# A change to a kernel

A Trainium2 kernel in raw Bass. Each change is traced through the code before it is run; then its result is given, and at the end why.

## The inputs

From the reference program:

~~~python
D_MODEL = 1024
BATCH = 1
SEQ = 128
DEPTH = 2
DEC_BATCH = 1
DEC_SEQ = 256
PAST_LEN = 128
GRID_W = 64
MIX_WIDTH = D_MODEL
GM_HEADS = 4
GM_HEAD_DIM = 64
GM_WIDTH = GM_HEADS * GM_HEAD_DIM
CHUNK = 128
HY_WIDTH = MIX_WIDTH // 4
HY_ORDER = 2
HY_SHORT = 3
HY_EMB_DIM = 33
HY_FILTER_HIDDEN = 64
HY_DECAY_TARGET = 1e-2
HY_DECAY_PCT_SHORT = 0.3
HY_DECAY_PCT_LONG = 1.5
MLA_NOPE = 64
MLA_ROPE = 32
MLA_V = 64
MLA_WIDTH = MIX_WIDTH - GM_WIDTH - HY_WIDTH
MLA_HEADS = MLA_WIDTH // MLA_V
MLA_Q_LORA = D_MODEL // 4
MLA_KV_LORA = D_MODEL // 8
ROPE_THETA = 10000.0
Q_BLOCK = 128
SPLIT_SIZES = (GM_WIDTH, GM_WIDTH, 3 * HY_WIDTH, MLA_Q_LORA, MLA_KV_LORA, MLA_ROPE)
SPLIT_POINTS = tuple(int(s) for s in np.cumsum(SPLIT_SIZES)[:-1])
IN_COLS = sum(SPLIT_SIZES)
MOE_GROUPS = 4
MOE_EXPERTS_PER_GROUP = 8
MOE_N_EXPERTS = MOE_GROUPS * MOE_EXPERTS_PER_GROUP
MOE_TOP_K = 2
MOE_D_EXPERT = 256
ALPHA = (2.0 * DEPTH) ** 0.25
BETA = (8.0 * DEPTH) ** -0.25
LN_EPS = 1e-5
~~~

The reference program's inputs, by name, type and shape:

~~~text
x_prompt: float32 [1, 128, 1024]
x_sample: float32 [1, 256, 1024]
c: float32 [1, 1024]
cache_ckv: float32 [1, 2, 128, 128]
cache_kpe: float32 [1, 2, 128, 32]
c_ctx: float32 [1024]
ln_in_g: float32 [1024]
ln_in_b: float32 [1024]
w_mod: float32 [2, 1024, 6144]
b_mod: float32 [2, 6144]
w_in: float32 [2, 1024, 1696]
gm_ln_g: float32 [2, 256]
gm_ln_b: float32 [2, 256]
gm_ws: float32 [2, 4, 128, 128]
gm_bs: float32 [2, 4, 128]
hy_conv_w: float32 [2, 3, 768]
hy_conv_b: float32 [2, 768]
hy_f_w1: float32 [2, 33, 64]
hy_f_b1: float32 [2, 64]
hy_f_w2: float32 [2, 64, 64]
hy_f_b2: float32 [2, 64]
hy_f_w3: float32 [2, 64, 1024]
hy_f_freq: float32 [2, 2, 64]
hy_bias: float32 [2, 2, 256]
mla_gq: float32 [2, 256]
mla_gkv: float32 [2, 128]
mla_wuq: float32 [2, 256, 768]
mla_wukv: float32 [2, 128, 1024]
w_out: float32 [2, 1024, 1024]
ln1_g: float32 [2, 1024]
ln1_b: float32 [2, 1024]
ln2_g: float32 [2, 1024]
ln2_b: float32 [2, 1024]
moe_w_gr: float32 [2, 1024, 4]
moe_b_gr: float32 [2, 4]
moe_w_er: float32 [2, 1024, 4, 8]
moe_b_er: float32 [2, 4, 8]
moe_w_gate: float32 [2, 32, 1024, 256]
moe_w_up: float32 [2, 32, 1024, 256]
moe_w_down: float32 [2, 32, 256, 1024]
~~~

## The kernel

This version passes the check below. Parts that the changes do not touch are left out, as marked.

~~~python
from contextlib import ExitStack
import math
import numpy as np
import concourse.bass as bass
from concourse import mybir
F32 = mybir.dt.float32
F32R = mybir.dt.float32r
I32 = mybir.dt.int32
ACT = mybir.ActivationFunctionType
ALU = mybir.AluOpType
AX = mybir.AxisListType
P = 128
D = 1024
K8 = D // P
DEPTH = 2
TT = 3
TOK = TT * P
# ... lines 18 to 20 left out
HEADS = 8
QK = 96
ROPE = 32
CH = 256
FH = 64
EMB = 33
MLA_COLS = 416
GROUPS = 4
EPG = 8
# ... lines 30 to 34 left out
MOD_CHUNKS = 6 * D // 256
MOD_GROUP = 8
MOD_GROUPS = DEPTH * MOD_CHUNKS // MOD_GROUP
IN_CHUNKS = ((0, 256), (256, 256), (512, 256), (768, 256), (1024, 256), (1280, 144), (1424, 136), (1560, 136))
OUT_CHUNKS = 4
MOE_CHUNKS = GROUPS * EPG * 3
ALPHA = (2.0 * DEPTH) ** 0.25
LN_EPS = 1e-5
RMS_EPS = 1e-6
QK_SCALE = 1.0 / math.sqrt(QK)
SMALL_LOADS = 6
MAGIC = 1.5 * 2.0 ** 23
TWO_PI_HI = 6.28125
TWO_PI_LO = 2.0 * math.pi - 6.28125
PI_SAFE = 3.1415925
BIG = 1.0e30
C_ID, C_TRI, C_ONE, C_IOTA = 0, 128, 256, 384
# ... lines 52 to 56 left out
DFT_COLS = 2560
A_U = 4 * D
A_MLA = A_U + 2304
A_UTOK = A_MLA + TT * MLA_COLS
A_DFT = A_UTOK + TT * CH
ARENA = 2 * D + 2 * SPLIT * CHUNK
# ... lines 63 to 80 stand in the diff
    h=3, hT_raw=8, hT=8, uv=3, hy=3, mla=3,
    zc=6, gm_var=1, gm_std=1, vh=1, s_raw=2, a=1, aT_raw=2, aT=2,
    rms_ss=1, rms_var=1, rms_std=1, mla_n=1, wuq_sw=1, latT_raw=4, latT=4,
# ... lines 84 to 95 left out
PAIR = 2 * EPG
# ... lines 97 to 99 left out
def build(nc, a, outs):
    ctx = ExitStack()
    def sb(name, shape, dt=F32):
        return ctx.enter_context(nc.sbuf_tensor(name, shape, dt))
    def sem(name):
        return ctx.enter_context(nc.semaphore(name))
    ps = [ctx.enter_context(nc.psum_tensor(f"bank{i}", [P, 512], F32)) for i in range(8)]
# ... lines 107 to 109 left out
    act_t = sb("act_t", [P, K8, TOK])
# ... lines 111 to 116 left out
    region_k_at = nc.sbuf_base - 4 * 4096
    region_s = sb("region_s", [P, TT * D])
    region_q = sb("region_q", [P, HEADS * TOK])
    region_q_at = nc.sbuf_base - 4 * HEADS * TOK
    region_v = sb("region_v", [P, 2048])
    region_v_at = nc.sbuf_base - 4 * 2048
    region_u = arena[:, A_U:A_U + 2304]
    mla = arena[:, A_MLA:A_MLA + TT * MLA_COLS].rearrange("p (t n) -> p t n", t=TT)
    utok = arena[:, A_UTOK:A_UTOK + TT * CH].rearrange("p (t n) -> p t n", t=TT)
# ... lines 126 to 133 stand in the diff
    rows = sb("rows", [P, 932])
    cols = sb("cols", [P, 32])
    fw = sb("fw", [FH, DEPTH, 132])
    st = sb("st", [P, 128])
    xi = sb("xi", [P, 4], I32)
# ... lines 139 to 141 left out
    w_hi = nc.alloc_sbuf_tensor_at("w_hi", [P, SPLIT, CHUNK], F32R, offset=arena_at + 4 * 2 * D)
    w_lo = nc.alloc_sbuf_tensor_at("w_lo", [P, SPLIT, CHUNK], F32R, offset=arena_at + 4 * (2 * D + SPLIT * CHUNK))
    x_hi = nc.alloc_sbuf_tensor_at("x_hi", [P, 2, K8, P], F32R, offset=region_k_at)
    x_lo = nc.alloc_sbuf_tensor_at("x_lo", [P, 2, K8, P], F32R, offset=region_k_at + 4 * 2 * K8 * P)
# ... lines 146 to 151 stand in the diff
    zc = region_a[:, 0:6 * TOK].rearrange("p (c t) -> p c t", c=6)
    kT = region_k[:].rearrange("p (h t) -> p h t", h=HEADS)
    v_sb = region_v[:].rearrange("p (k n) -> p k n", k=4)
    spec = region_s[:].rearrange("p (b c n) -> p b c n", b=3, c=2)
    hy = region_q[:, 0:6 * 387].rearrange("p (c t) -> p c t", c=6)
    qT = region_q[:].rearrange("p (h t) -> p h t", h=HEADS)
# ... lines 158 to 168 left out
    f_arg = region_u[0:FH, 0:384]
    f_n = region_u[0:FH, 384:768]
    hid1 = region_u[0:FH, 768:1152]
    hid2 = (region_u[0:FH, 1152:1536], ropeT[0:FH].rearrange("p c n -> p (c n)")[:, 0:TOK])
    zT = region_u[0:EMB, 1536:1920]
    rows_by_half = [r.rearrange("p (a d) -> p a d", a=3) for r in (act_t[:].rearrange("p k t -> p (k t)"), region_s[:])]
    next_lat_shift = wukv[:]
    spare = arena[:, 0:4 * D]
    cqT = spare[:, 2048:2816].rearrange("p (c t) -> p c t", c=2)
    ckvT = spare[:, 2816:3328]
    kpeb = spare[:, 3328:3712].rearrange("p (t n) -> p t n", t=4)
# ... lines 180 to 188 stand in the diff
    wslot = region_q[:, 2944:2960].rearrange("p (v n) -> p v n", n=8)
    ident = cst[:, C_ID:C_ID + P]
    tri = cst[:, C_TRI:C_TRI + P]
# ... lines 192 to 194 left out
    for name in ("x_in", "cond_in", "mlp_in", "taps_in", "cT", "mod_zero", "bmod_in", "mod_sum", "mod_out", "mod0_out",
                 "ln_var", "ln_std", "ln_scale", "normed", "pool_step", "x0", "chunk_done", "small_in", "cache_in",
# ... lines 197 to 202 left out
    e_extra = [{n: sem(f"x{l}_" + n) for n in MOE_NAMES} for l in range(DEPTH)]
    moe_full = [sem(f"moe_full{i}") for i in range(RING)]
    x_full = [[sem(f"x{l}_full{i}") for i in range(RING)] for l in range(DEPTH)]
    def at(name, l, i=None):
        return l * PER[name] + (PER[name] if i is None else i)
    mod_dram = nc.dram_tensor("mod_rows", (DEPTH, 2, 6 * D), F32, kind="Internal").ap()
# ... lines 209 to 212 left out
    def store_group(engine, g, done="mod_out"):
        engine.wait_ge(s["mod_sum"], g + 1)
        for c in range(2):
            dst = mod_rows(g // 3, c, g % 3 * 2, 2).rearrange("a b j n -> (a j) b n")
            src = mod_sums[c:P:32, g * 512:(g + 1) * 512]
            engine.dma_start(dst, src.rearrange("p (b n) -> p b n", n=64)).then_inc(s[done], 16)
# ... lines 219 to 222 left out
    def fuse_rows(engine, link, three, shift_lat, tmp):
        for scale, shift in ((three[:, 1, :], three[:, 0, :]), (three[:, 2, :], shift_lat)):
            link(engine.tensor_scalar(scale, scale, 1.0, None, ALU.add))
            link(engine.tensor_tensor(tmp, scale, lnr[:, 1, :], ALU.mult))
            link(engine.tensor_tensor(shift, shift, tmp, ALU.add))
            link(engine.tensor_tensor(scale, scale, lnr[:, 0, :], ALU.mult))
    block = ctx.enter_context(nc.Block())
    @block.sync
    def _(sp):
        sp.dma_start(fw[:], a["fw"].rearrange("l p n -> p l n")).then_inc(s["mlp_in"], 16)
        sp.dma_start(zT, a["z_t"]).then_inc(s["mlp_in"], 16)
        sp.dma_start(craw[:, 0, :], a["c_ctx"].rearrange("(p k) -> p k", k=K8)).then_inc(s["cond_in"], 16)
        sp.dma_start(craw[:, 1, :], a["c"].rearrange("a (p k) -> p (a k)", k=K8)).then_inc(s["cond_in"], 16)
        def slot(n, cols, k):
            return ring[:, n % RING, 0:cols * k].rearrange("p (k n) -> p k n", k=k)
        for l in range(DEPTH):
# ... lines 239 to 242 left out
            for n in range(first, n1):
                kind, g, c = STREAM[n]
                if kind == "mod":
                    i = g * MOD_GROUP + c
                    wm = a["w_mod"][i // MOD_CHUNKS].rearrange("(p k) n -> p k n", k=K8)
                    dst, src = slot(n, 256, K8), wm[:, :, i % MOD_CHUNKS * 256:(i % MOD_CHUNKS + 1) * 256]
                elif kind == "in":
                    c0, width = IN_CHUNKS[c]
                    dst, src = slot(n, width, K8), wi[:, :, c0:c0 + width]
                else:
                    dst, src = slot(n, D, 2), wo[:, 2 * c:2 * c + 2, :]
                if n - RING >= first:
                    sp.wait_ge(s["chunk_done"], n - RING + 1)
                sp.dma_start(dst, src).then_inc(ring_full[n % RING], 16)
# ... lines 257 to 260 left out
            with sp.Fori(0, GROUPS // 2) as it:
                for i, (kind, e) in enumerate(order(PAIR)):
                    sp.wait_ge(e_main["lo"], it * (3 * PAIR) + (l * MOE_CHUNKS + i + 1))
                    sp.dma_start(ring[:, i % RING, :], expert(kind, it * PAIR + e)).then_inc(moe_full[i % RING], 16)
            sp.wait_ge(s["regs"], at("regs", l))
            extra = sp.value_load(xi[0:1, 0:1], min_val=0, max_val=EXTRA)
            def extra_loads(i):
                g = sp.value_load(xi[0:1, 1 + i:2 + i], min_val=0, max_val=GROUPS - 1)
                for j, (kind, e) in enumerate(order(EPG)):
                    if i == 0 and j < RING:
                        sp.wait_ge(e_main["lo"], (l + 1) * MOE_CHUNKS + j + 1)
                    sp.wait_ge(e_extra[l]["lo"], i * EPG * 3 + j + 1)
                    sp.dma_start(ring[:, j % RING, :], expert(kind, g * EPG + e)).then_inc(x_full[l][j % RING], 16)
            with sp.If(extra >= 1):
                extra_loads(0)
                with sp.If(extra >= 2):
                    extra_loads(1)
                    sp.wait_ge(e_extra[l]["lo"], RING + 2 * EPG * 3)
                sp.wait_ge(e_extra[l]["lo"], RING + EPG * 3)
# ... lines 280 to 282 left out
    def _(pool):
# ... lines 284 to 288 left out
        def link(ins):
            steps[0] += 1
            ins.then_inc(s["pool_step"], 1)
            pool.wait_ge(s["pool_step"], steps[0])
        def affine(t, done):
            link(pool.tensor_tensor(x[:, t, :], x[:, t, :], lnr[:, 0, :], ALU.mult))
            pool.tensor_tensor(x[:, t, :], x[:, t, :], lnr[:, 1, :], ALU.add).then_inc(s[done], 1)
        def mod_row(dst, l, c, i):
            src = mod_dram[l, c:c + 1, i * D:(i + 1) * D]
            return pool.dma_start(dst, src.to_broadcast([P, D]))
        def half_rows(l, half):
            for i, (c, what) in enumerate(((0, 0), (0, 1), (1, 1))):
                mod_row(rows_by_half[half][:, i, :], l, c, 3 * half + what).then_inc(s["mod12_in"], 16)
        for l in range(DEPTH):
# ... lines 303 to 306 left out
            def load_taps():
                pool.dma_start(w3, a["hy_f_w3"][l]).then_inc(s["taps_in"], 16)
                pool.dma_start(decay, a["decay"]).then_inc(s["taps_in"], 16)
                pool.dma_start(dft, a["dft"]).then_inc(s["taps_in"], 16)
            if l == 0:
                load_taps()
                pool.wait_ge(s["mod0_out"], 16 * MOD_OUTS)
                mod_row(next_lat_shift, l, 1, 0).then_inc(s["mod12_in"], 16)
                half_rows(l, 0)
            small = s["small_in"]
# ... lines 317 to 323 stand in the diff
                load_taps()
                for t in range(TT):
                    pool.wait_ge(s["h"], at("h", l, t + 1))
                    affine(t, "x2")
            pool.wait_ge(s["h"], at("h", l))
            pool.dma_start(wukv[:], a["mla_wukv"][l]).then_inc(small, 16)
            pool.dma_start(cckv, a["cache_ckv"][0, l]).then_inc(s["cache_in"], 16)
            if l == 0:
                pool.wait_ge(s["x0"], TT)
            else:
                pool.wait_ge(s["x2"], at("x2", l - 1))
            row(lnr[:, 0, :], a["ln1_g"][l]).then_inc(s["ln_in"], 16)
            row(lnr[:, 1, :], a["ln1_b"][l]).then_inc(s["ln_in"], 16)
            pool.dma_start(kpeb[:, 3, 64:96], a["cache_kpe"][0, l]).then_inc(s["cache_in"], 16)
            if l == 0:
                store_group(pool, 1)
# ... lines 340 to 364 left out
            if l + 1 < DEPTH:
                pool.wait_ge(s["lg_raw"], at("lg_raw", l))
                half_rows(l + 1, 0)
# ... lines 368 to 374 stand in the diff
            pool.dma_start(dst, x[:, t, :]).then_inc(s["y_out"], 16)
        pool.wait_ge(s["state_out"], 16 * 2 * DEPTH)
        pool.wait_ge(s["y_out"], 16 * TT)
    @block.tensor
    def _(pe):
        def filter_hidden(l, i):
# ... lines 381 to 393 stand in the diff
                              start=True, stop=True).then_inc(s["filt_raw"], 1)
        def filter_spectra(l):
# ... lines 396 to 407 stand in the diff
            n = PLACE[kind, l, c]
            pe.wait_ge(ring_full[n % RING], 16 * (n // RING + 1))
            return ring[:, n % RING, :]
# ... lines 411 to 417 stand in the diff
                        mm = pe.matmul(ps[MOD_BANK[g]][32 * j:32 * j + 32, c * 64:c * 64 + 64], cT[:, k, :],
                                       w[:, k, j * 64:j * 64 + 64], start=(k == 0), stop=(k == K8 - 1),
                                       tile_position=(0, 32 * j), skip_group_check=True)
                mm.then_inc(s["chunk_done"], 1)
# ... lines 422 to 454 stand in the diff
                    for k in range(K8):
# ... lines 456 to 468 stand in the diff
                for k in range(K8):
                    mm = pe.matmul(ps[3 + c % 4][:, 0:TOK], w[:, k, c % 2 * P:c % 2 * P + P], act_t[:, k, :],
                                   start=(k == 0), stop=(k == K8 - 1))
                if c % 2 == 1:
                    mm.then_inc(s["chunk_done"], 1)
            if l == 0:
                mod_sums_of(3)
            pe.wait_ge(s["uv"], at("uv", l))
            for c, (c0, n) in enumerate(IN_CHUNKS[5:]):
# ... lines 478 to 493 left out
            pe.wait_ge(s["hy"], at("hy", l))
            for c in range(2):
                for t in range(TT):
                    mm = pe.transpose(ps[3 + c][:, t * P:(t + 1) * P], uv[:, t, c * P:(c + 1) * P], ident)
                mm.then_inc(s["aT_raw"], 1)
            pe.wait_ge(s["mla_n"], at("mla_n", l))
            pe.wait_ge(s["cache_in"], 32 * (l + 1))
            for c in range(2):
                for t in range(TT):
                    mm = pe.transpose(ps[(6, 2)[c]][:, t * P:(t + 1) * P], mla[:, t, c * P:(c + 1) * P], ident)
                mm.then_inc(s["latT_raw"], 1)
            for t in range(4):
                mm = pe.transpose(ps[0][:, t * P:(t + 1) * P], mla[:, t, 256:384] if t < TT else cckv, ident)
            mm.then_inc(s["latT_raw"], 1)
            for t in range(4):
                mm = pe.transpose(ps[5][0:QK, t * P:(t + 1) * P], kpeb[:, t, :], ident)
            mm.then_inc(s["latT_raw"], 1)
            if l == 0:
                mod_sums_of(4, range(3, MOD_GROUP))
# ... lines 513 to 546 left out
            pe.wait_ge(s["wuq_sw"], at("wuq_sw", l))
# ... lines 548 to 560 left out
            pe.wait_ge(s["mod_sum"], MOD_GROUPS)
# ... lines 562 to 663 left out
            def run(experts, slot0, e, chunk0, v0, loop, tokens_in, g0=None):
                q0 = v0 * EPG
                ex_by, v_by = loop * PAIR, loop * 2
# ... lines 667 to 671 left out
                def gate_up(ex, kind):
                    j = ex % 2
                    if kind == "G":
                        if q0 > 0 or ex >= 2:
                            pe.wait_ge(e["hid"], ex_by + (q0 + ex - 1))
                        if ex % EPG == 0:
                            sem_in, value, by = tokens_in(ex // EPG)
# ... lines 679 to 687 left out
                def turn(ex):
                    pe.wait_ge(e["hid"], ex_by + (q0 + ex + 1))
                    if q0 > 0 or ex >= 1:
                        pe.wait_ge(e["hd_lo"], ex_by + (q0 + ex))
                    for k in range(2):
                        mm = pe.transpose(ps[2][:, k * P:(k + 1) * P], hd[:, ex % 2, k:FF:2], ident)
                    mm.then_inc(e["hd_raw"], 1)
                def down(ex):
                    first, last = ex % EPG == 0, ex % EPG == EPG - 1
# ... lines 697 to 703 stand in the diff
                                mm = pe.matmul(ps[4 + half][:, :], hs[:, ex % 2, k * P:(k + 1) * P],
                                               ws[:, k, half * 512:(half + 1) * 512],
                                               start=(first and k == 0 and i == 0), stop=(last and k == 1 and i == 2),
# ... lines 707 to 718 stand in the diff
                for ex in range(1, experts):
                    gate_up(ex, "G")
# ... lines 721 to 761 left out
    def _(act):
# ... lines 763 to 767 left out
        act.wait_ge(s["mod_zero"], 1)
        for l in range(DEPTH):
            bview = a["b_mod"][l].rearrange("(b j n) -> j b n", j=4, n=64)
            for c in range(2):
                act.dma_start(mod_sums[c:P:32, l * 1536:(l + 1) * 1536].rearrange("p (b n) -> p b n", n=64),
                              bview).then_inc(s["bmod_in"], 16)
# ... lines 774 to 776 left out
        def filter_hidden(l, i):
            act.wait_ge(s["sin_in"], at("sin_in", l, i + 1))
            act.activation(hid1 if i == 0 else hid2[l], f_arg, ACT.Sin).then_inc(s["hid"], 1)
        def norm(base, t):
            act.wait_ge(s["ln_var"], base + t + 1)
            act.activation(st[:, 64 + t:65 + t], st[:, 60 + t:61 + t], ACT.Sqrt).then_inc(s["ln_std"], 1)
# ... lines 783 to 807 stand in the diff
                act.activation(hy[:, c, 1:1 + P], bank[:, 0:P], ACT.Copy)
                mm = act.activation(hy[:, c, 2 + P:2 + TOK], bank[:, P:TOK], ACT.Copy)
                if c % 2 == 1:
                    mm.then_inc(s["hy"], 1)
            act.wait_ge(s["chunk_done"], last_chunk("in", l, 7))
            for t in range(TT):
                act.activation(mla[:, t, :], ps[t][:, 0:MLA_COLS], ACT.Copy).then_inc(s["mla"], 1)
# ... lines 815 to 824 left out
            for c in range(2):
                act.wait_ge(s["aT_raw"], at("aT_raw", l, c + 1))
                act.activation(act_t[:, c, :], ps[3 + c][:, 0:TOK], ACT.Copy).then_inc(s["aT"], 1)
            for c in range(2):
                act.wait_ge(s["latT_raw"], at("latT_raw", l, c + 1))
                act.activation(cqT[:, c, :], ps[(6, 2)[c]][:, 0:TOK], ACT.Copy).then_inc(s["latT"], 1)
            act.wait_ge(s["latT_raw"], at("latT_raw", l, 3))
            act.activation(ckvT, ps[0][:, :], ACT.Copy).then_inc(s["latT"], 1)
# ... lines 833 to 836 left out
            for o in range(2):
                act.wait_ge(s["ut_raw"], at("ut_raw", l, 2 * o + 1))
                act.activation(utok[:, 0:2, :].rearrange("p t n -> p (t n)"), ps[0][:, :], ACT.Copy).then_inc(s["ut"], 1)
                act.wait_ge(s["ut_raw"], at("ut_raw", l, 2 * o + 2))
                act.activation(utok[:, 2, :], ps[1][:, 0:256], ACT.Copy).then_inc(s["ut"], 1)
            for hh in range(HEADS):
# ... lines 843 to 845 left out
                act.activation(qT[0:64, hh, P:TOK], ps[b][0:64, P:TOK], ACT.Copy).then_inc(s["q_nope"], 1)
            for g in range(4):
                act.wait_ge(s["k_raw"], at("k_raw", l, g + 1))
                act.activation(kT[0:64, 2 * g, :], ps[4 + 2 * (g % 2)][0:64, :], ACT.Copy)
                act.activation(kT[0:64, 2 * g + 1, :], ps[5 + 2 * (g % 2)][0:64, :], ACT.Copy).then_inc(s["kT"], 1)
            for t in range(4):
                act.wait_ge(s["v_raw"], at("v_raw", l, t + 1))
                act.activation(v_sb[:, t, :], ps[t][:, :], ACT.Copy).then_inc(s["v"], 1)
# ... lines 854 to 886 left out
            def gathered(e, half, slot, g, loop=0):
                act.wait_ge(e["x_raw"], loop * 4 + (2 * g + half + 1))
                act.activation(x_hi[:, slot, 4 * half:4 * half + 4, :],
                               ps[3][:, :].rearrange("p (k n) -> p k n", k=4), ACT.Copy).then_inc(e["x_hi"], 1)
            def picked(e, slot, g, loop=0):
                act.wait_ge(e["picked"], loop * 2 + (g + 1))
                act.activation(selT[:, slot, :, :], ps[7][:, 0:384].rearrange("p (t n) -> p t n", t=TT), ACT.Copy)
                act.activation(wslot[:, slot, :], ps[7][:, 384:392], ACT.Copy).then_inc(e["rest"], 1)
            def run(experts, e, full, full0, chunk0, v0, loop, g0=None):
                q0 = v0 * EPG
                ex_by, v_by, c_by = loop * PAIR, loop * 2, loop * (3 * PAIR)
                def high(c):
                    act.wait_ge(full[c % RING], loop * (16 * 3 * PAIR // RING) + 16 * (full0 + c // RING + 1))
                    act.wait_ge(e["done"], c_by + (chunk0 + c + 1))
                    act.activation(w_hi[:, c % SPLIT, :], ring[:, c % RING, :], ACT.Copy).then_inc(e["hi"], 1)
                for c in range(SPLIT):
                    high(c)
                for c, (kind, ex) in enumerate(order(experts)):
                    if kind == "G" and ex > 0 or (kind, ex) == ("D", experts - 1):
                        turned = ex - 1 if kind == "G" else ex
                        act.wait_ge(e["hd_raw"], ex_by + (q0 + turned + 1))
                        act.activation(hd_hi[:, turned % 2, :], ps[2][:, 0:FF], ACT.Copy).then_inc(e["hd_hi"], 1)
                    if kind == "U":
                        act.wait_ge(e["done"], c_by + (SPLIT + chunk0 + c + 1))
                        if q0 > 0 or ex >= 2:
                            act.wait_ge(e["hid"], ex_by + (q0 + ex - 1))
# ... lines 913 to 918 left out
                                picked(e, 1 - nth, g0 + 1 + nth, loop)
                    if kind == "D" and ex % EPG == EPG - 1:
                        act.wait_ge(e["done"], c_by + (SPLIT + chunk0 + c + 1))
# ... lines 922 to 928 stand in the diff
            g0 = l * GATHERS
            for half in range(2):
                gathered(e_main, half, 0, g0)
            picked(e_main, 0, g0)
            act.wait_ge(s["mod0_out"], 16 * MOD_OUTS)
# ... lines 934 to 951 left out
    def _(dve):
        steps = [0]
        def link(ins):
            steps[0] += 1
            ins.then_inc(s["dve_step"], 1)
            dve.wait_ge(s["dve_step"], steps[0])
        def norm_stats(t):
            xt, lnst = x[:, t, :], st[:, 80 + 14 * t:94 + 14 * t]
            dve.bn_stats(lnst[:, 0:6], xt[:, 0:512])
            link(dve.bn_stats(lnst[:, 6:12], xt[:, 512:1024]))
            link(dve.bn_aggr(lnst[:, 12:14], lnst[:, 0:12]))
            dve.tensor_scalar(st[:, 60 + t:61 + t], lnst[:, 13:14], LN_EPS, None, ALU.add).then_inc(s["ln_var"], 1)
        def norm_scale(base, t):
            dve.wait_ge(s["ln_std"], base + t + 1)
            rstd = st[:, 124 + t:125 + t]
            link(dve.reciprocal(rstd, st[:, 64 + t:65 + t]))
            dve.tensor_scalar(st[:, 76 + t:77 + t], st[:, 92 + 14 * t:93 + 14 * t], -1.0, rstd, ALU.mult, ALU.mult)\
                .then_inc(s["ln_scale"], 1)
        def affine(base, t, done):
            dve.wait_ge(s["normed"], base + t + 1)
            link(dve.tensor_tensor(x[:, t, :], x[:, t, :], lnr[:, 0, :], ALU.mult))
            dve.tensor_tensor(x[:, t, :], x[:, t, :], lnr[:, 1, :], ALU.add).then_inc(s[done], 1)
        def modulated(half, t, done, base=None):
# ... lines 975 to 985 left out
        dve.memset(mod_sums, 0.0).then_inc(s["mod_zero"], 1)
# ... lines 987 to 992 left out
        def filter_hidden(l, i):
            if i == 0:
                dve.wait_ge(s["filt_in"], at("filt_in", l))
                if l > 0:
# ... lines 997 to 1003 stand in the diff
            link(dve.scalar_tensor_tensor(f_arg, f_n, -TWO_PI_HI, f_arg, ALU.mult, ALU.add))
            link(dve.scalar_tensor_tensor(f_arg, f_n, -TWO_PI_LO, f_arg, ALU.mult, ALU.add))
            dve.tensor_scalar(f_arg, f_arg, PI_SAFE, -PI_SAFE, ALU.min, ALU.max).then_inc(s["sin_in"], 1)
        def filter_taps(l):
            dve.wait_ge(s["taps_in"], 48 * (l + 1))
            for t in range(TT):
                for o in range(2):
                    dve.wait_ge(s["filt_raw"], at("filt_raw", l, 2 * t + o + 1))
                    raw = ps[2 * t + o]
                    dve.tensor_tensor(f_tmp[:, 0:CH], raw[:, 0:CH], decay[:, t, :], ALU.mult)
                    link(dve.scalar_tensor_tensor(f_tmp[:, CH:2 * CH], raw[:, CH:2 * CH], cst[:, C_MASK + t:C_MASK + t + 1],
                                                  decay[:, t, :], ALU.mult, ALU.mult))
                    dve.tensor_tensor(f_sum[:, t, o * CH:(o + 1) * CH], f_tmp[:, 0:CH], f_tmp[:, CH:2 * CH], ALU.add)
                    last = dve.tensor_tensor(f_dif[:, t, o * CH:(o + 1) * CH], f_tmp[:, 0:CH], f_tmp[:, CH:2 * CH],
                                             ALU.subtract)
                    if o == 0:
                        link(last)
# ... lines 1021 to 1026 stand in the diff
                sw = wuq_sw[:, c, :].rearrange("p (h n) -> p h n", n=ROPE)
                dve.tensor_copy(sw[:, :, 0:ROPE:2], pe_cols[:, :, 65:QK:2])
                last = dve.tensor_copy(sw[:, :, 1:ROPE:2], pe_cols[:, :, 64:QK:2])
            last.then_inc(s["wuq_sw"], 1)
            for col in (0, 1 + P, 2 + TOK):
                link(dve.memset(hy[:, :, col:col + 1], 0.0))
        dve.wait_ge(s["mlp_in"], 32)
# ... lines 1034 to 1053 stand in the diff
                dve.wait_ge(s["mod12_in"], 64)
# ... lines 1055 to 1065 stand in the diff
            sq4 = utok.rearrange("p t (h d) -> p t h d", h=4)
            def per_head(c):
                return st[:, c:c + 12].rearrange("p (t h) -> p t h", t=TT)
# ... lines 1069 to 1071 left out
            link(dve.tensor_tensor(vh4, v4, per_head(0).unsqueeze(3).to_broadcast([P, TT, 4, GW]), ALU.subtract))
# ... lines 1073 to 1101 left out
            dve.tensor_tensor(kpeb[:, 1:3, 64:96], kpeb[:, 1:3, 64:96], turn, ALU.add).then_inc(s["mla_n"], 1)
            for hh in range(4):
# ... lines 1104 to 1107 left out
                last = dve.scalar_tensor_tensor(u, mixed, bs_c[:, hh:hh + 1], u, ALU.add, ALU.mult)
            last.then_inc(s["a"], 1)
            dve.wait_ge(s["hT_raw"], at("hT_raw", l))
            for c in range(6):
                dve.wait_ge(s["hy"], at("hy", l, c // 2 + 1))
                for o, i, n in ((0, 0, P), (P, P + 1, LAT)):
                    link(dve.tensor_scalar(zc[:, c, o:o + n], hy[:, c, i + 1:i + 1 + n], cw[:, 1, c:c + 1],
                                           cw[:, 3, c:c + 1], ALU.mult, ALU.add))
                    link(dve.scalar_tensor_tensor(zc[:, c, o:o + n], hy[:, c, i:i + n], cw[:, 0, c:c + 1],
                                                  zc[:, c, o:o + n], ALU.mult, ALU.add))
                    last = dve.scalar_tensor_tensor(zc[:, c, o:o + n], hy[:, c, i + 2:i + 2 + n], cw[:, 2, c:c + 1],
                                                    zc[:, c, o:o + n], ALU.mult, ALU.add)
                last.then_inc(s["zc"], 1)
            dve.wait_ge(s["zc"], at("zc", l))
            if l == 0:
                add_group(4)
            for o in range(2):
                for b in range(3):
                    dve.wait_ge(s["uf_raw"], at("uf_raw", l, 3 * o + b + 1))
                    uc, us = ps[2 + b][:, 0:CH], ps[2 + b][:, CH:2 * CH]
                    hc, hs = spec[:, b, 0, o * CH:(o + 1) * CH], spec[:, b, 1, o * CH:(o + 1) * CH]
                    for part, (f, g, op) in enumerate(((hc, hs, ALU.subtract), (hs, hc, ALU.add))):
                        dve.tensor_tensor(ytmp[:, 0:CH], uc, f, ALU.mult)
                        link(dve.tensor_tensor(ytmp[:, CH:2 * CH], us, g, ALU.mult))
                        last = dve.tensor_tensor(yfre[:, b, part, :], ytmp[:, 0:CH], ytmp[:, CH:2 * CH], op)
                        if part == 0:
                            link(last)
                    last.then_inc(s["yf"], 1)
# ... lines 1136 to 1154 left out
            for hh in range(HEADS):
# ... lines 1156 to 1163 left out
                for i, (o, n) in enumerate(((0, 384), (384, P), (512, 384))):
                    last = dve.tensor_scalar(probs[:, o:o + n], probs[:, o:o + n], st[:, 42 + i:43 + i], None, ALU.mult)
                last.then_inc(s["pn"], 1)
# ... lines 1167 to 1172 left out
            for t in range(TT):
# ... lines 1174 to 1177 left out
                for half in range(2):
                    cols = slice(half * 512, (half + 1) * 512)
                    last = dve.tensor_tensor(h[:, t, cols], ps[2 * t + half][:, :], gates[:, min(t, 1), cols], ALU.mult)
# ... lines 1181 to 1204 left out
            for t in range(TT):
                last = dve.tensor_tensor(prod[:, t], logits[:, t, 4:36].rearrange("p (g e) -> p g e", g=4),
# ... lines 1207 to 1214 left out
            dve.tensor_tensor(rt[:, 292:295], rt[:, 416:419], rt[:, 340:343], ALU.subtract).then_inc(s["lg_sh"], 1)
# ... lines 1216 to 1253 left out
            def pick(v, e, loop=0):
                for t in range(TT):
                    who = tgt[:, t, bass.ds(loop * 2 + v, 1)]
                    last = dve.tensor_scalar(sel[:, t, :], iota, who, None, ALU.is_equal)
                last.then_inc(e["sel"], 1)
# ... lines 1259 to 1264 left out
            def run(experts, slot0, e, chunk0, v0, loop, rest_in, g0=None):
                q0 = v0 * EPG
                ex_by, v_by, c_by = loop * PAIR, loop * 2, loop * (3 * PAIR)
                def low(c):
                    dve.wait_ge(e["hi"], c_by + (chunk0 + c + 1))
                    dve.tensor_tensor(w_lo[:, c % SPLIT, :], ring[:, c % RING, :], w_hi[:, c % SPLIT, :].bitcast(F32),
                                      ALU.subtract).then_inc(e["lo"], 1)
                def summed(visit, t):
                    dve.wait_ge(e["sct"], v_by * TT + (TT * (v0 + visit) + t + 1))
                    for half in range(2):
                        dst = moe[:, t, half * 512:(half + 1) * 512]
                        last = dve.tensor_tensor(dst, dst, ps[6 + half][:, :], ALU.add)
                    last.then_inc(e["acc"], 1)
                for c in range(SPLIT):
                    low(c)
                for c, (kind, ex) in enumerate(order(experts)):
                    if kind == "G" and ex > 0 or (kind, ex) == ("D", experts - 1):
                        turned = ex - 1 if kind == "G" else ex
                        dve.wait_ge(e["hd_hi"], ex_by + (q0 + turned + 1))
                        dve.tensor_tensor(hd_lo[:, turned % 2, :], ps[2][:, 0:FF],
                                          hd_hi[:, turned % 2, :].bitcast(F32), ALU.subtract).then_inc(e["hd_lo"], 1)
                    if kind == "U":
                        if ex % EPG == 0:
                            sem_in, value, by = rest_in(ex // EPG)
# ... lines 1289 to 1293 left out
                        dve.scalar_tensor_tensor(hd[:, ex % 2, :], ps[ex % 2][:, FF:2 * FF],
                                                 wslot[:, sl, ex % EPG:ex % EPG + 1], sg[:, ex % 2, :],
                                                 ALU.mult, ALU.mult).then_inc(e["hid"], 1)
                        if experts == PAIR:
# ... lines 1298 to 1300 left out
                            if ex in SCATTER:
                                summed(0, SCATTER[ex])
                            if ex in (1, 8):
# ... lines 1304 to 1309 stand in the diff
                    summed(experts // EPG - 1, t)
            g0 = l * GATHERS
            pick(0, e_main)
# ... lines 1313 to 1315 left out
            with dve.Fori(0, GROUPS // 2) as it:
                run(PAIR, 0, e_main, l * MOE_CHUNKS, l * GROUPS, it, lambda visit: (e_main["rest"], g0 + visit + 1, 2), g0)
# ... lines 1318 to 1353 left out
def packed(w):
# ... lines 1355 to 1364 left out
    return dict(
        rows=np.concatenate([flat(n) for n in ("gm_ln_g", "gm_ln_b", "mla_gq", "mla_gkv", "moe_b_gr", "moe_b_er")], 1),
        cols=np.concatenate(columns, 2),
        fw=np.concatenate([w1, np.asarray(w["hy_f_w2"]), np.asarray(w["hy_f_b1"])[:, :, None],
# ... lines 1369 to 1372 left out
def tables():
# ... lines 1374 to 1395 left out
    dft = np.zeros((P, DFT_COLS))
# ... lines 1397 to 1430 left out
~~~

## The check

Each version is built for the chip and then run in the instruction-level simulator with its race detector on. The run must end, and the outputs must be finite and agree with the reference within bounds. A version can fail by a data race, a semaphore race, a deadlock, NaN or inf, wrong values, a read of memory that it has not written, or a refusal by the build. The simulator fills memory that was never written with NaN and refuses most reads of bytes that still belong to an earlier tile. The race detector takes semaphore waits and drains, with what follows from them, as order. Queue order serves between TensorE's matmuls and transposes, except in the row-tile case below; on another engine it does not order a compute instruction's write after an earlier compute instruction's read, whatever the distance. It also counts as data races, when nothing orders them, two engines on one PSUM bank and 32-partition quadrant, reads included; two matmuls from different row tiles of one tiling mode into one bank and quadrant; and two Pool instructions in which different Q7 cores both read or both write the same 16 partitions, the cores being counted from each operand's start partition. A wait on an engine's compute instruction covers its earlier compute instructions. Most reads of SBUF or PSUM bytes last written under another tensor's name are refused, padding included.

## Change 1, to the kernel above

~~~diff
--- before.py
+++ after.py
@@ -63,18 +63,19 @@
 A_CT = A_DFT + DFT_COLS
 assert A_CT + 34 * K8 <= ARENA - MOD_GROUPS * 512
 def stream():
-    def mod(*groups):
-        return [("mod", g, i) for g in groups for i in range(MOD_GROUP)]
+    def mod(*groups, chunks=range(MOD_GROUP)):
+        return [("mod", g, i) for g in groups for i in chunks]
     def w_in(l, *chunks):
         return [("in", l, c) for c in chunks]
     out = [[("out", l, c) for c in range(OUT_CHUNKS)] for l in range(DEPTH)]
-    return (mod(0, 1) + w_in(0, 0, 1) + mod(2) + w_in(0, 2, 3, 4) + mod(3) + w_in(0, 5, 6, 7) + mod(4, 5) + out[0]
+    return (mod(0) + mod(1, chunks=range(4)) + w_in(0, 0, 1) + mod(1, chunks=range(4, MOD_GROUP)) + mod(2)
+            + w_in(0, 2, 3, 4) + mod(3) + w_in(0, 5, 6, 7) + mod(4, 5) + out[0]
             + w_in(1, *range(len(IN_CHUNKS))) + out[1])
 STREAM = stream()
 PLACE = {chunk: n for n, chunk in enumerate(STREAM)}
-SPEC_BANKS = ((6, 7), (4, 5), (6, 7))
-HT_BANKS = (6, 7, 6, 7, 0, 6, 1, 7)
-MOD_BANK = (7, 6, 7, 7, 7, 7)
+SPEC_BANKS = (((0, 1), (2, 3), (4, 5)), ((6, 7), (4, 5), (6, 7)))
+HT_BANKS = ((6, 0, 1, 2, 3, 4, 5, 6), (6, 7, 6, 7, 0, 6, 1, 7))
+MOD_BANK = (6, 7, 7, 7, 7, 7)
 MOD_OUTS = 2
 PER = dict(
     filt_in=1, hid_in=1, sin_in=2, hid=2, filt_raw=6, filt_eo=3, spec_raw=3, spec=3,
@@ -126,8 +127,10 @@
     dft = arena[:, A_DFT:A_DFT + DFT_COLS]
     cst = sb("cst", [P, C_END])
     ropeT = sb("ropeT", [QK, 2, LAT])
-    wuq = sb("wuq", [P, 2, HEADS * QK])
-    wuq_sw = sb("wuq_sw", [P, 2, HEADS * ROPE])
+    region_w = sb("region_w", [P, 2048])
+    region_w_at = nc.sbuf_base - 4 * 2048
+    wuq = region_w[:, 0:2 * HEADS * QK].rearrange("p (c n) -> p c n", c=2)
+    wuq_sw = region_w[:, 2 * HEADS * QK:2048].rearrange("p (c n) -> p c n", c=2)
     wukv = sb("wukv", [P, HEADS * 128])
     wsT = sb("wsT", [P, 4, P])
     wr = sb("wr", [P, K8, 36])
@@ -146,6 +149,9 @@
     hd_hi = nc.alloc_sbuf_tensor_at("hd_hi", [P, 2, FF], F32R, offset=region_v_at + 4 * 768)
     hd_lo = nc.alloc_sbuf_tensor_at("hd_lo", [P, 2, FF], F32R, offset=region_q_at + 4 * 2432)
     mod_sums = arena[:, ARENA - MOD_GROUPS * 512:ARENA]
+    y_hi = nc.alloc_sbuf_tensor_at("y_hi", [P, D], F32R, offset=region_q_at + 4 * 384)
+    y_lo = nc.alloc_sbuf_tensor_at("y_lo", [P, D], F32R, offset=region_w_at + 4 * D)
+    selT = nc.alloc_sbuf_tensor_at("selT", [P, 2, TT, P], F32R, offset=region_v_at)
     cT = arena[:, A_CT:A_CT + 32 * K8].rearrange("p (k n) -> p k n", k=K8)
     craw = arena[:, A_CT + 32 * K8:A_CT + 34 * K8].rearrange("p (c k) -> p c k", c=2)
     h = region_a[:].rearrange("p (t d) -> p t d", t=TT)
@@ -180,9 +186,7 @@
     cckv = spare[:, 3712:3840]
     qtmp = spare[:, 3840:4096]
     moe = region_s[:].rearrange("p (t d) -> p t d", t=TT)
-    selT = region_v[:, 0:768].rearrange("p (v t n) -> p v t n", v=2, t=TT)
     sel = region_q[:, 0:384].rearrange("p (t n) -> p t n", t=TT)
-    y_sb = region_q[:, 384:1408]
     sg = region_q[:, 1408:1920].rearrange("p (b n) -> p b n", b=2)
     hd = region_q[:, 1920:2432].rearrange("p (b n) -> p b n", b=2)
     rt = region_v[:, 1536:2048]
@@ -317,7 +321,7 @@
             row(rows[:], a["rows"][l]).then_inc(small, 16)
             pool.dma_start(cols[:], a["cols"][l]).then_inc(small, 16)
             pool.dma_start(wsT[:].rearrange("p h q -> p (h q)"), a["gm_ws_t"][l]).then_inc(small, 16)
-            pool.dma_start(wuq[:], a["mla_wuq"][l].rearrange("(c p) n -> p c n", p=P)).then_inc(small, 16)
+            pool.dma_start(wuq, a["mla_wuq"][l].rearrange("(c p) n -> p c n", p=P)).then_inc(small, 16)
             pool.dma_start(wr[:].rearrange("p k n -> p (k n)"), a["w_router"][l]).then_inc(small, 16)
             if l > 0:
                 pool.wait_ge(s["ln_var"], norms(l - 1, 2, 1))
@@ -368,7 +372,7 @@
                 mod_row(next_lat_shift, l + 1, 1, 0).then_inc(s["mod12_in"], 16)
                 pool.wait_ge(s["mod12_in"], 64 * (2 * l + 3))
                 pool.wait_ge(s["ln_in"], 32 * (2 * l + 3))
-                fuse_rows(pool, link, rows_by_half[0], next_lat_shift, wuq[:].rearrange("p c n -> p (c n)")[:, 0:D])
+                fuse_rows(pool, link, rows_by_half[0], next_lat_shift, region_w[:, 0:D])
         for t in range(TT):
             pool.wait_ge(s["x2"], at("x2", DEPTH - 1, t + 1))
             dst = outs[0][0] if t == 0 else outs[1][0, (t - 1) * P:t * P]
@@ -381,13 +385,13 @@
             if i == 0:
                 if l > 0:
                     pe.wait_ge(s["sin_in"], at("sin_in", l - 1))
-                pe.matmul(ps[0][0:FH, 0:TOK], fw[0:EMB, l, 0:64], zT, start=True, stop=True).then_inc(s["filt_in"], 1)
+                pe.matmul(ps[7][0:FH, 0:TOK], fw[0:EMB, l, 0:64], zT, start=True, stop=True).then_inc(s["filt_in"], 1)
             else:
                 pe.wait_ge(s["hid"], at("hid", l, 1))
-                pe.matmul(ps[1][0:FH, 0:TOK], fw[:, l, 64:128], hid1, start=True, stop=True).then_inc(s["hid_in"], 1)
+                pe.matmul(ps[7][0:FH, 0:TOK], fw[:, l, 64:128], hid1, start=True, stop=True).then_inc(s["hid_in"], 1)
         def filter_taps(l):
             pe.wait_ge(s["taps_in"], 48 * (l + 1))
-            pe.wait_ge(s["hid"], at("hid", DEPTH - 1))
+            pe.wait_ge(s["hid"], at("hid", l))
             for t in range(TT):
                 for o in range(2):
                     pe.matmul(ps[2 * t + o][:, :], hid2[l][:, t * P:(t + 1) * P], w3[:, o * 512:(o + 1) * 512],
@@ -396,12 +400,12 @@
             pe.wait_ge(s["filt_eo"], at("filt_eo", l))
             for b in range(3):
                 tiles = (0,) if b == 0 else (1, 2)
-                if b == 2:
+                if b == 2 and l > 0:
                     pe.wait_ge(s["spec"], at("spec", l, 1))
                 for part, (m_ctx, m_lat, src) in enumerate(((G_C, F_C, f_sum), (G_S, F_S, f_dif))):
                     for i, t in enumerate(tiles):
                         o = m_ctx if b == 0 else m_lat + i * 256 + (b - 1) * P
-                        mm = pe.matmul(ps[SPEC_BANKS[b][part]][:, :], dft[:, o:o + P], src[:, t, :],
+                        mm = pe.matmul(ps[SPEC_BANKS[l][b][part]][:, :], dft[:, o:o + P], src[:, t, :],
                                        start=(i == 0), stop=(i == len(tiles) - 1))
                 mm.then_inc(s["spec_raw"], 1)
         def loaded(kind, l, c):
@@ -411,7 +415,7 @@
         def mod_sums_of(g, chunks=range(MOD_GROUP)):
             for c in chunks:
                 if c == 0 and g >= 2:
-                    pe.wait_ge(s["mod_sum"], 1 if g == 2 else g)
+                    pe.wait_ge(s["mod_sum"], g)
                 w = loaded("mod", g, c).rearrange("p (k n) -> p k n", k=K8)
                 for k in range(K8):
                     for j in range(4):
@@ -422,33 +426,38 @@
         pe.wait_ge(s["mlp_in"], 32)
         filter_hidden(0, 0)
         pe.wait_ge(s["cT"], 2)
-        mod_sums_of(0, range(2))
+        mod_sums_of(0, range(3))
         filter_hidden(0, 1)
-        mod_sums_of(0, range(2, 4))
+        mod_sums_of(0, range(3, 6))
         filter_hidden(1, 0)
-        mod_sums_of(0, range(4, 6))
+        mod_sums_of(0, range(6, MOD_GROUP))
         filter_hidden(1, 1)
-        mod_sums_of(0, range(6, MOD_GROUP))
         filter_taps(0)
-        mod_sums_of(1)
+        pe.wait_ge(s["sin_in"], at("sin_in", 1))
+        mod_sums_of(1, range(2))
+        filter_spectra(0)
+        mod_sums_of(1, range(2, 4))
         pe.wait_ge(s["x_in"], 16 * (TT + 2))
         for l in range(DEPTH):
             if l > 0:
                 filter_taps(l)
             pe.wait_ge(s["h"], at("h", l))
             if l == 0:
-                pe.wait_ge(s["mod_sum"], 2)
+                pe.wait_ge(s["mod_sum"], 1)
+                pe.wait_ge(s["spec"], at("spec", l))
+            banks = HT_BANKS[l]
             for k in range(K8):
-                if HT_BANKS[k] in HT_BANKS[:k]:
-                    earlier = max(i for i in range(k) if HT_BANKS[i] == HT_BANKS[k])
+                if banks[k] in banks[:k]:
+                    earlier = max(i for i in range(k) if banks[i] == banks[k])
                     pe.wait_ge(s["hT"], at("hT", l, earlier + 1))
-                if k == 4:
+                if l > 0 and k == 4:
                     pe.wait_ge(s["filt_eo"], at("filt_eo", l, 1))
                 for t in range(TT):
-                    mm = pe.transpose(ps[HT_BANKS[k]][:, t * P:(t + 1) * P], h[:, t, k:D:K8], ident)
+                    mm = pe.transpose(ps[banks[k]][:, t * P:(t + 1) * P], h[:, t, k:D:K8], ident)
                 mm.then_inc(s["hT_raw"], 1)
             pe.wait_ge(s["hT"], at("hT", l))
-            pe.wait_ge(s["filt_eo"], at("filt_eo", l, 2))
+            if l > 0:
+                pe.wait_ge(s["filt_eo"], at("filt_eo", l, 2))
             for c in range(2):
                 w = loaded("in", l, c).rearrange("p (k n) -> p k n", k=K8)
                 for t in range(TT):
@@ -456,13 +465,14 @@
                         mm = pe.matmul(ps[t][:, c * 256:(c + 1) * 256], act_t[:, k, t * P:(t + 1) * P], w[:, k, :],
                                        start=(k == 0), stop=(k == K8 - 1))
                 mm.then_inc(s["chunk_done"], 1)
-            filter_spectra(l)
             if l == 0:
-                pe.wait_ge(s["spec"], at("spec", l))
+                mod_sums_of(1, range(4, MOD_GROUP))
                 mod_sums_of(2)
+            else:
+                filter_spectra(l)
             for c in range(6):
                 w = loaded("in", l, 2 + c // 2).rearrange("p (k n) -> p k n", k=K8)
-                if 1 <= c <= 3:
+                if l > 0 and 1 <= c <= 3:
                     pe.wait_ge(s["spec"], at("spec", l, (0, 2, 2, 3)[c]))
                 if c == 4:
                     pe.wait_ge(s["hy"], at("hy", l, 1))
@@ -697,7 +707,7 @@
                     hi, lo = weights("D", ex)
                     pe.wait_ge(e["hd_lo"], ex_by + (q0 + ex + 1))
                     if first and v0 + ex > 0:
-                        pe.wait_ge(e["y"], v_by * 2 + 2 * (v0 + ex // EPG))
+                        pe.wait_ge(e["y"], v_by * 4 + 4 * (v0 + ex // EPG))
                     for k in range(2):
                         for i, (hs, ws) in enumerate(((hd_hi, hi), (hd_hi, lo), (hd_lo, hi))):
                             for half in range(2):
@@ -707,12 +717,14 @@
                                                skip_group_check=True)
                     mm.then_inc(e["done"], 1)
                 def scatter(visit, t):
-                    pe.wait_ge(e["y"], v_by * 2 + 2 * (v0 + visit + 1))
+                    pe.wait_ge(e["y"], v_by * 4 + 4 * (v0 + visit + 1))
                     if v0 + visit > 0 or t > 0:
                         pe.wait_ge(e["acc"], v_by * TT + (TT * (v0 + visit) + t))
-                    for half in range(2):
-                        mm = pe.matmul(ps[6 + half][:, :], selT[:, (slot0 + visit) % 2, t, :],
-                                       y_sb[:, half * 512:(half + 1) * 512], start=True, stop=True)
+                    for i, y in enumerate((y_hi, y_lo)):
+                        for half in range(2):
+                            mm = pe.matmul(ps[6 + half][:, :], selT[:, (slot0 + visit) % 2, t, :],
+                                           y[:, half * 512:(half + 1) * 512], start=(i == 0), stop=(i == 1),
+                                           skip_group_check=True)
                     mm.then_inc(e["sct"], 1)
                 gate_up(0, "G")
                 gate_up(0, "U")
@@ -783,25 +795,29 @@
             act.wait_ge(s["ln_scale"], base + t + 1)
             act.activation(x[:, t, :], x[:, t, :], ACT.Identity, scale=st[:, 124 + t:125 + t],
                            bias=st[:, 76 + t:77 + t]).then_inc(s["normed"], 1)
+        def spectra(l):
+            for b in range(3):
+                act.wait_ge(s["spec_raw"], at("spec_raw", l, b + 1))
+                act.activation(spec[:, b, 0, :], ps[SPEC_BANKS[l][b][0]][:, :], ACT.Copy)
+                act.activation(spec[:, b, 1, :], ps[SPEC_BANKS[l][b][1]][:, :], ACT.Copy).then_inc(s["spec"], 1)
         filter_hidden(0, 0)
         norm(0, 0)
         filter_hidden(0, 1)
         norm(0, 1)
         filter_hidden(1, 0)
+        store_group(act, 0, "mod0_out")
+        filter_hidden(1, 1)
         norm(0, 2)
-        filter_hidden(1, 1)
-        store_group(act, 0, "mod0_out")
+        spectra(0)
         for l in range(DEPTH):
             for k in range(K8):
                 act.wait_ge(s["hT_raw"], at("hT_raw", l, k + 1))
-                act.activation(act_t[:, k, :], ps[HT_BANKS[k]][:, 0:TOK], ACT.Copy).then_inc(s["hT"], 1)
+                act.activation(act_t[:, k, :], ps[HT_BANKS[l][k]][:, 0:TOK], ACT.Copy).then_inc(s["hT"], 1)
             act.wait_ge(s["chunk_done"], last_chunk("in", l, 1))
             for t in range(TT):
                 act.activation(uv[:, t, :], ps[t][:, :], ACT.Gelu_apprx_tanh).then_inc(s["uv"], 1)
-            for b in range(3):
-                act.wait_ge(s["spec_raw"], at("spec_raw", l, b + 1))
-                act.activation(spec[:, b, 0, :], ps[SPEC_BANKS[b][0]][:, :], ACT.Copy)
-                act.activation(spec[:, b, 1, :], ps[SPEC_BANKS[b][1]][:, :], ACT.Copy).then_inc(s["spec"], 1)
+            if l > 0:
+                spectra(l)
             for c in range(6):
                 act.wait_ge(s["chunk_done"], last_chunk("in", l, 2 + c // 2))
                 bank = ps[3 + c % 4]
@@ -922,7 +938,7 @@
                         if v0 + ex // EPG > 0:
                             act.wait_ge(e["sct"], v_by * TT + TT * (v0 + ex // EPG))
                         for half in range(2):
-                            act.activation(y_sb[:, half * 512:(half + 1) * 512], ps[4 + half][:, :], ACT.Copy)\
+                            act.activation(y_hi[:, half * 512:(half + 1) * 512], ps[4 + half][:, :], ACT.Copy)\
                                 .then_inc(e["y"], 1)
                     if c + SPLIT < 3 * experts:
                         high(c + SPLIT)
@@ -997,7 +1013,7 @@
                     dve.wait_ge(s["hid"], at("hid", l - 1))
             else:
                 dve.wait_ge(s["hid_in"], at("hid_in", l))
-            link(dve.tensor_scalar(f_arg, ps[i][0:FH, 0:TOK], fw[:, l, 128 + i:129 + i], fw[:, l, 130 + i:131 + i],
+            link(dve.tensor_scalar(f_arg, ps[7][0:FH, 0:TOK], fw[:, l, 128 + i:129 + i], fw[:, l, 130 + i:131 + i],
                                    ALU.add, ALU.mult))
             link(dve.tensor_scalar(f_n, f_arg, 0.5 / math.pi, MAGIC, ALU.mult, ALU.add))
             link(dve.tensor_scalar(f_n, f_n, MAGIC, None, ALU.subtract))
@@ -1021,6 +1037,7 @@
                     else:
                         last.then_inc(s["filt_eo"], 1)
                         dve.wait_ge(s["filt_eo"], at("filt_eo", l, t + 1))
+        def swap_queries(l):
             dve.wait_ge(s["small_in"], 16 * SMALL_LOADS * (l + 1))
             for c in range(2):
                 pe_cols = wuq[:, c, :].rearrange("p (h n) -> p h n", n=QK)
@@ -1034,20 +1051,24 @@
         filter_hidden(0, 0)
         dve.wait_ge(s["x_in"], 16 * (TT + 2))
         dve.wait_ge(s["ln_in"], 32)
-        for t in range(TT):
-            norm_stats(t)
-            norm_scale(0, t)
-            if t + 1 < TT:
-                filter_hidden((t + 1) // 2, (t + 1) % 2)
-            affine(0, t, "x0")
-        filter_hidden(1, 1)
-        dve.wait_ge(s["bmod_in"], 16 * 2 * DEPTH)
-        dve.wait_ge(s["mod_zero"], 1)
         def add_group(g):
             dve.wait_ge(s["chunk_done"], last_chunk("mod", g, MOD_GROUP - 1))
             sums = mod_sums[:, g * 512:(g + 1) * 512]
             dve.tensor_tensor(sums, sums, ps[MOD_BANK[g]][:, :], ALU.add).then_inc(s["mod_sum"], 1)
+        def input_norm(t):
+            norm_stats(t)
+            norm_scale(0, t)
+            affine(0, t, "x0")
+        input_norm(0)
+        filter_hidden(0, 1)
+        input_norm(1)
+        filter_hidden(1, 0)
+        dve.wait_ge(s["bmod_in"], 16 * 2 * DEPTH)
+        dve.wait_ge(s["mod_zero"], 1)
         add_group(0)
+        filter_hidden(1, 1)
+        input_norm(2)
+        filter_taps(0)
         for l in range(DEPTH):
             if l == 0:
                 dve.wait_ge(s["x0"], TT)
@@ -1055,11 +1076,12 @@
                 for t in range(TT):
                     modulated(0, t, "h")
             dve.wait_ge(s["h"], at("h", l))
+            if l > 0:
+                filter_taps(l)
+            swap_queries(l)
+            link(dve.memset(kpeb[:, :, 0:64], 0.0))
             if l == 0:
                 add_group(1)
-            filter_taps(l)
-            link(dve.memset(kpeb[:, :, 0:64], 0.0))
-            if l == 0:
                 add_group(2)
             v4 = uv[:, :, CH:2 * CH].rearrange("p t (h d) -> p t h d", h=4)
             vh4 = vh.rearrange("p t (h d) -> p t h d", h=4)
@@ -1304,6 +1326,12 @@
                                 nth = ex // 8
                                 dve.wait_ge(e["picked"], loop * 2 + (g0 + 1 + nth))
                                 pick(1 + nth, e, loop)
+                    if kind == "D" and ex % EPG == EPG - 1:
+                        for half in range(2):
+                            dve.wait_ge(e["y"], v_by * 4 + (4 * (v0 + ex // EPG) + half + 1))
+                            part = slice(half * 512, (half + 1) * 512)
+                            dve.tensor_tensor(y_lo[:, part], ps[4 + half][:, :], y_hi[:, part].bitcast(F32),
+                                              ALU.subtract).then_inc(e["y"], 1)
                     if c + SPLIT < 3 * experts:
                         low(c + SPLIT)
                 for t in range(TT):
~~~

### Trace

1. Diff, in order.
- Stream: mod group 1 split around `w_in(0, 0, 1)`. SPEC_BANKS and HT_BANKS become per layer; MOD_BANK becomes `(6, 7, 7, 7, 7, 7)`.
- wuq and wuq_sw become views of a new `region_w` of 2048 columns.
- y_hi (region_q+384), y_lo (region_w+1024) and selT (region_v) become F32R tensors.
- Pool: wuq DMA destination, fuse tmp `region_w[:, 0:D]`.
- PE: filter_hidden in bank 7, filter_spectra of layer 0 hoisted, new hT banks, mod order.
- PE MoE: `e["y"]` counts 4 per visit; scatter in two passes (y_hi, y_lo).
- ACT: spectra(l) hoisted for layer 0; y_hi written.
- DVE: filter in bank 7, swap_queries split out, prologue reordered, y_lo computed with two increments of `e["y"]` per visit.

2. Stream and PE order. PE consumes mod 0, mod 1 chunks 0..3, in 0 and 1, mod 1 chunks 4..7, mod 2. The new `return` lists exactly that, and PLACE follows it, so ring slots and `chunk_done` numbers agree. add_group(1) waits for chunk 7 of group 1, which is last.

3. Bank 7. Does filter_hidden collide with itself? The trips: (0,1) waits hid 1, after DVE has read bank 7 and raised sin_in; (1,0) waits sin_in 2; (1,1) waits hid 3. Then `pe.wait_ge(s["sin_in"], at("sin_in", 1))` (4) precedes mod group 1 in bank 7. Closed. Group 0 is alone in bank 6 until `mod_sum` 1, which PE waits for before hT uses bank 6.

4. Banks 0 to 5, layer 0. Taps fill 0..5; DVE reads them and raises filt_eo to 3; filter_spectra(0) waits for that before writing (0,1), (2,3), (4,5). ACT copies them and raises spec; PE waits spec 3 before hT uses 0..5. For k=7, bank 6 was used at k=0, and `earlier` gives 0, hence hT 1. In-chunks 0 and 1 then write banks 0..2 after all 8 hT. Group 1's remaining chunks and group 2 use bank 7; group 2 waits mod_sum 2. Clear.

5. Is there a cycle in the prologue? DVE: fh(0,0), norm 0, fh(0,1), norm 1, fh(1,0), add_group(0), fh(1,1), norm 2, taps. ACT: hid 1, norm 0, hid 2, norm 1, hid 3, store_group (mod_sum 1), hid 4, norm 2, spectra. PE: after fh(1,0) it finishes mod 0 without needing DVE, so add_group(0) proceeds, store_group follows, and fh(1,1) on PE needs hid 3, which precedes the store. No cycle. Group 0 holds 2048 columns per condition, enough for shift and scale of half 0.

6. Does spec in region_s, now written earlier, meet anything? `half_rows(l, 0)` goes to act_t; region_s takes half 1, which is requested later. The places of f_sum, f_dif and f_tmp are in left-out lines, so those are not judged.

7. Operand rules. Scatter multiplies F32R selT by F32R y_hi or y_lo, one dtype on both sides. Halves go to banks 6 and 7: for i=0 both `start`, for i=1 both accumulate; per bank the first matmul clears and the second adds, as the Trainium skill's PSUM page requires. The DVE subtraction takes one PSUM input and one SBUF input, legal by the same page. 512 columns is one bank.

8. region_w sharing. Pool's fuse uses columns 0..1023, y_lo uses 1024..2047: disjoint. But layer 1's `pool.dma_start(wuq, ...)` writes columns 0..1535, and on the printed lines it precedes `pool.wait_ge(s["ln_var"], norms(l - 1, 2, 1))`. Before it, lg_raw, mod12_in and ln_in waits are printed, none of which follows the MoE of layer 0. That would leave the DMA unordered with y_lo in columns 1024..1535. Lines 303 to 306, at the top of the Pool layer loop, are left out and could hold a wait; a possible data race, not settled.

9. The y counter, first visit (v_by=0, v0=0, ex=7). ACT: waits `done` (and `sct` for later visits), then for half 0 and half 1 `act.activation(y_hi[...], ps[4 + half]...).then_inc(e["y"], 1)`, with no wait between. DVE:
`dve.wait_ge(e["y"], v_by * 4 + (4 * (v0 + ex // EPG) + half + 1))`
then the subtraction with `.then_inc(e["y"], 1)`.
Half 0 waits for y ≥ 1. Only ACT's half 0 can supply that, since DVE has not yet raised it. Good.
Half 1 waits for y ≥ 2. Does 2 mean ACT's half 1 has finished? The increments available are ACT half 0 (1), ACT half 1 (1) and DVE half 0 (1). ACT half 0 plus DVE half 0 gives 2 without ACT half 1. ACT half 0 plus ACT half 1 gives 2 as well. So two different sets of increments meet this wait.

10. Can another line close it? ACT's second activation waits for nothing of DVE, and DVE's second wait names only `e["y"]`. Nothing orders ACT half 1 with DVE half 0's increment; the engines are independent processors that synchronise only through semaphores, as the Trainium skill's big-picture page states. The likely timing, with ACT half 1 close behind, does not remove the alternative. If DVE passes early, it reads `y_hi[:, 512:1024]` while ACT writes it and shares bank 5 with ACT.

11. Later visits. Second visit (ex=15): ACT waits sct before half 0, so y is 4; DVE waits 5, then 6, with the same ambiguity: 4 + ACT + DVE = 6. The last visit is alike, and the extra visits use the same code. PE's waits (4, 8, ...) need every increment and are sound.

12. Weighing. The prologue moves close on printed lines; the wuq overlap depends on left-out lines. The half-1 wait on `e["y"]` is ambiguous on every schedule: two engines raise one semaphore unordered, and the wait value can be reached by either. The forecast is a semaphore race at the first visit of the layer 0 MoE. A data race over wuq and y_lo, or over y_hi and bank 5, is the second choice.

Verdict before the run: it fails with a semaphore race (chance of passing: 5 in 100).

### Result

The version failed with a data race.

~~~text
RaceCondition: Single-core race (core 0)
WRITE(y_lo_56) without proper synchronization with prior op WRITE(region_w) that updates small_in to 160, but this WRITE only waited on small_in >= 96. The prior op is SDMA packets on SWDGE queue 0 (qPoolDynamic) engines 0,1,2,3,4,5,6,7,8,9,10,11,12,13,14,15 (#48 on engine 0).
Prior Instruction I-1428 :  PL DMACopy out=[dt.float32@region_w_set:[[2048, 128], [768, 2], [1, 768]]] in=[dt.float32@in_mla_wuq_set+196608:[[768, 128], [98304, 2], [1, 768]]] queue=qPoolDynamic mode=Copy oob_is_err=True cce_op=AluOpType.bypass single_packet=False ant_dge_precooked=False  update:S[small_in]+=16
Current Instruction I-12619 : DVE TensorTensor wait:S[e_y]>=R[DVE_tmp_12616] out=[dt.float32r@y_lo_56_set:[[1024, 128], [1, 512]]] in=[dt.float32@bank4_set:[[512, 128], [1, 512]], dt.float32@y_hi_55_set:[[1024, 128], [1, 512]]] op=AluOpType.subtract  update:S[e_y]++1
~~~

## Trying a fix

Step 8 found this. The prior WRITE(region_w), with `small_in` reaching 160, is the layer 1 wuq load: offset 196608 is one layer of 2 * 128 * 768. DVE's y_lo write had waited only for layer 0's 96. The load must follow layer 0's MoE. Step 9's `e["y"]` slip also needs mending.

~~~diff
--- before.py
+++ after.py
@@ -322,5 +322,4 @@
             pool.dma_start(cols[:], a["cols"][l]).then_inc(small, 16)
             pool.dma_start(wsT[:].rearrange("p h q -> p (h q)"), a["gm_ws_t"][l]).then_inc(small, 16)
-            pool.dma_start(wuq, a["mla_wuq"][l].rearrange("(c p) n -> p c n", p=P)).then_inc(small, 16)
             pool.dma_start(wr[:].rearrange("p k n -> p (k n)"), a["w_router"][l]).then_inc(small, 16)
             if l > 0:
@@ -331,4 +330,5 @@
                     affine(t, "x2")
             pool.wait_ge(s["h"], at("h", l))
+            pool.dma_start(wuq, a["mla_wuq"][l].rearrange("(c p) n -> p c n", p=P)).then_inc(small, 16)
             pool.dma_start(wukv[:], a["mla_wukv"][l]).then_inc(small, 16)
             pool.dma_start(cckv, a["cache_ckv"][0, l]).then_inc(s["cache_in"], 16)
@@ -1328,6 +1328,6 @@
                                 pick(1 + nth, e, loop)
                     if kind == "D" and ex % EPG == EPG - 1:
+                        dve.wait_ge(e["y"], v_by * 4 + (4 * (v0 + ex // EPG) + 2))
                         for half in range(2):
-                            dve.wait_ge(e["y"], v_by * 4 + (4 * (v0 + ex // EPG) + half + 1))
                             part = slice(half * 512, (half + 1) * 512)
                             dve.tensor_tensor(y_lo[:, part], ps[4 + half][:, :], y_hi[:, part].bitcast(F32),
~~~

For layer 1 the wuq load now follows Pool's waits on `ln_var` and `h`, likely both behind the last MoE sum, whose `sct` wait covers the reads of y_lo. `small_in` keeps six loads per layer, and the full-count wait in `swap_queries` already needed wukv. At `4v + 2` only both ACT halves can complete the count, since DVE's increments follow the wait. Left-out partial waits on `small_in`, or an unseen layer 1 fault, remain the risk. Chance of passing: 84 in 100.

The patched version passed the check.

The pass confirms that ordering the layer 1 `wuq` load behind layer 0's MoE cures the reported fault; the patched version was not run on a chip. The single wait at `4v + 2` closes the ambiguity by the code, but no run tested it alone. Given up are the early `wuq` load, in layer 0 too, and any overlap of DVE's half 0 with ACT's half 1. What `ln_var` and `h` cover rested partly on left-out lines.

## Why change 1 failed

The deciding rule is the check's: a DMA and a compute access to the same bytes are ordered by semaphore waits and drains, with what follows from them, that lead back to the completion of the earlier of the two. Before the change `wuq` had a tensor of its own and `y_sb` lay in `region_q`, so the prefetch during the MoE met no MoE result. The new `region_w` gave columns 1024 to 1535 to both `wuq` and `y_lo`.

A run on a chip could give wrong values too, since nothing holds DVE back. `y_lo` can overwrite layer 1's query weights, or the DMA can overwrite `y_lo`.

The trace in hindsight. Step 8 found the pair but closed with "a possible data race, not settled". A Pool wait in left-out lines before the load could have put it behind the MoE: in lines 303 to 306, or in lines 340 to 364 of layer 0's turn, which the step did not name. The run shows that none did.

Step 12 then ranked the faults wrongly, putting the half-1 wait first and the `wuq` overlap second. The reported subtraction reads bank 4, so it is half 0, which DVE issues before the wait for half 1. The overlap with `wuq` already exists at that instruction, since `y_lo[:, 0:512]` is columns 1024 to 1535 of `region_w`.

Steps 9 to 11 hold as a reading of the code: ACT half 0 plus DVE half 0, or both ACT halves, can make `e["y"]` reach 2. The message does not show that fault, so the failing run neither confirms it nor rules it out. The patched version lacks it, because DVE waits for both ACT halves before it raises `e["y"]` itself.

To carry over. When a weight tensor becomes a view of a region shared with a new scratch tensor, check that its next-layer load is issued behind waits that cover the scratch's last write and last read. Making the scratch's writer wait until the load has completed would order the two, but the scratch would then overwrite the new weights.
